# Two-layer transformer trunk with mixed attention and convolutional feed-forward blocks

A Trainium2 kernel in Tile, and a series of changes to it. Each change is traced through the code, then its result is given.

`trunk` keeps the residual stream in four `X` tiles and runs `even` attention, a feed-forward block, `odd` attention and a second feed-forward block, with weight products formed by `mm3` as three matmuls on high and low parts. Weights arrive through `Weights`, whose `ahead` loads and splits unit after unit into the five `wh` and `wl` slots of `wpool`. In `even`, a loop over 32 attention units and a loop over 16 `D_UNITS` issue scores, turns and values, while `Fill` steps generators (`diff_v`, `diff_qk`, `project`) that slip projection products in between. PSUM banks are shared by tag, as `BANKS` lists. Semaphores come from the framework, which orders each access after the conflicting ones issued before it, so the order of issue inside `tc.manual_schedule` decides what a read sees.

## The inputs

The reference program's inputs, by name, type and shape:

~~~text
x: float32 [1, 512, 1024]
ev_pre_g: float32 [1, 1024]
ev_w_in: float32 [1, 1024, 1952]
ev_cq_g: float32 [1, 256]
ev_w_uq: float32 [1, 256, 768]
ev_ckv_g: float32 [1, 128]
ev_w_ukv: float32 [1, 128, 1024]
ev_lam_q1: float32 [1, 64]
ev_lam_k1: float32 [1, 64]
ev_lam_q2: float32 [1, 64]
ev_lam_k2: float32 [1, 64]
ev_subln_g: float32 [1, 128]
ev_w_out: float32 [1, 1024, 1024]
ev_post_g: float32 [1, 1024]
od_pre_g: float32 [1, 1024]
od_w_in: float32 [1, 1024, 3072]
od_w_out: float32 [1, 512, 1024]
od_post_g: float32 [1, 1024]
ffn_pre_g: float32 [2, 1024]
ffn_w_up: float32 [2, 1024, 5632]
ffn_conv_w: float32 [2, 3, 5632]
ffn_conv_b: float32 [2, 5632]
ffn_w_down: float32 [2, 2816, 1024]
ffn_post_g: float32 [2, 1024]
~~~

## The kernel

This version passes the check below. Parts that the changes do not touch are left out, as marked.

~~~python
import math
from contextlib import ExitStack
import numpy as np
import concourse.bass as bass
import concourse.tile as tile
from concourse import mybir
F32 = mybir.dt.float32
F32R = mybir.dt.float32r
BF16 = mybir.dt.bfloat16
AF = mybir.ActivationFunctionType
ALU = mybir.AluOpType
PSUM = bass.MemoryType.PSUM
SYNC = mybir.DependencyInfo(mybir.DependencyClass.Sync, mybir.DependencyReason.DATA)
P = 128
S = 512
D = 1024
NT = S // P
KD = D // P
EPS = 1e-6
BIG = 1e30
FF = 2816
NF = FF // P
HF = NF // 2
LAM_INIT = 0.8 - 0.6 * math.exp(0.0)
WARM = 16
TURN = 4
ORDER = (3, 2, 1, 0)
LATER = (0, 1, 2, 3, 4, 5, 6, 7, 10, 8, 9)
PAIRED = [f for k in range(HF) for f in (k, HF + k)]
TAIL = 4
class Weights:
    def __init__(self, nc, pool, units, depth, raw_pool=None):
        self.nc, self.pool, self.units, self.depth = nc, pool, units, depth
        self.raw_pool = raw_pool or pool
        self.raws, self.made, self.pos = [], [], 0
    def load(self):
        src, w = self.units[len(self.raws)]
        raw = self.raw_pool.tile([P, 1024], F32, tag="wraw", name="wraw", bufs=3)
        self.nc.sync.dma_start(raw[:, :w], src)
        self.raws.append(raw)
# ... lines 41 to 53 left out
    def pair(self):
        return (self.pool.tile([P, 1024], F32R, tag="wh", name="wh"),
                self.pool.tile([P, 1024], F32R, tag="wl", name="wl"))
    def split(self, h, l, raw, w):
        self.nc.scalar.copy(h[:, :w], raw[:, :w])
        self.nc.vector.tensor_tensor(l[:, :w], raw[:, :w], h[:, :w].bitcast(F32), ALU.subtract)
    def ahead(self, n):
        while len(self.made) < min(len(self.units), n):
            self._emit()
    def next(self):
        self.ahead(self.pos + self.depth)
        r = self.made[self.pos]
        self.made[self.pos] = None
        self.pos += 1
        return r
def trunk(tc, A, out):
    nc = tc.nc
    PE, ACT, DVE, POOL = nc.tensor, nc.scalar, nc.vector, nc.gpsimd
    with ExitStack() as top:
        cst = top.enter_context(tc.tile_pool(name="cst", bufs=1))
        glob = top.enter_context(tc.tile_pool(name="glob", bufs=1))
        wpool = top.enter_context(tc.tile_pool(name="wpool", bufs=5))
        chp = top.enter_context(tc.tile_pool(name="chp", bufs=2))
        gap = top.enter_context(tc.tile_pool(name="gap", bufs=1))
        GAP = 24
        def spacer(pool, w):
            POOL.memset(pool.tile([P, w], F32, tag="spacer", name="spacer", bufs=1)[:, 0:1], 0.0)
        pp = top.enter_context(tc.tile_pool(name="pp", bufs=1, space=PSUM))
        BANKS = {"a": 3, "s": 2, "t": 1, "o": 1, "n": 1}
        def bank(tag, name, *shape):
            t = pp.tile([P, S], F32, tag=tag, name=name, bufs=BANKS[tag])
            if not shape:
                return t[:]
            n = math.prod(shape)
            names = "abc"[:len(shape)]
            return t[:, :n].rearrange(f"p ({' '.join(names)}) -> p {' '.join(names)}",
                                      **dict(zip(names, shape)))
        dpool = top.enter_context(tc.tile_pool(name="dram", bufs=1, space=bass.MemoryType.DRAM))
        tc_dram = [dpool.tile([S, D], F32, tag=f"spill{n}", name=f"spill{n}") for n in range(2)]
        X = [glob.tile([P, D], F32, tag=f"X{i}", name=f"X{i}") for i in range(NT)]
        lead = cst.tile([P, 80], F32, tag="lead", name="lead")
        POOL.memset(lead[:, 0:1], 0.0)
        ident = cst.tile([P, P], F32, tag="ident", name="ident")
        epst = cst.tile([P, 4], F32, tag="epst", name="epst")
        mhalf = cst.tile([P, 4], F32, tag="mhalf", name="mhalf")
        spacer(gap, GAP)
        def load_x(i):
            nc.sync.dma_start(X[i][:], A["x"][i * P:(i + 1) * P, :])
        load_x(3)
        zero = chp.tile([P, P], F32, tag="s", name="zero")
        DVE.memset(zero[:], 0.0)
        warm = bank("o", "warm")
        for _ in range(WARM):
            PE.matmul(warm[:, :P], zero[:], zero[:], start=True, stop=True)
        POOL.memset(epst[:], EPS)
        POOL.memset(mhalf[:], -0.5)
        def ffn_units(layer):
            return ([(A["ffn_w_up"][layer, f, z], 1024) for f in range(NF) for z in range(2)]
                    + [lambda n=n: down[layer](n) for n in range(4 * HF)])
# ... lines 113 to 130 left out
        W = Weights(nc, wpool, units, 5)
        def gain(name, row):
            g = glob.tile([P, D], F32, tag="gain", name="gain", bufs=2)
            nc.sync.dma_start(g[:], A[name][row:row + 1, :].partition_broadcast(P))
            return g
        def split(h, l, src):
            ACT.copy(h, src)
            DVE.tensor_tensor(l, src, h.bitcast(F32), ALU.subtract)
        def rstd(ms, more=None):
            n = ms.shape[1]
            v = chp.tile([P, 4], F32, tag="rv", name="rv", bufs=4)
            r = chp.tile([P, 4], F32, tag="rr", name="rr", bufs=4)
            POOL.tensor_tensor(v[:, :n], ms, epst[:, :n], ALU.add)
            if more is not None:
                POOL.tensor_tensor(v[:, :n], v[:, :n], more, ALU.add)
            POOL.tensor_tensor(r[:, :n], v[:, :n], mhalf[:, :n], ALU.pow)
            return r
        def mean_square(src):
            w = src.shape[1]
            junk = chp.tile([P, D], BF16, tag="junk", name="junk", bufs=1)
            ms = chp.tile([P, 1], F32, tag="ms", name="ms", bufs=4)
            ACT.activation(junk[:, :w], src, AF.Square, scale=w ** -0.5, accum_out=ms[:])
            return rstd(ms[:])
        def new_xnT():
            return (glob.tile([P, KD, S], F32R, tag="xh", name="xh"),
                    glob.tile([P, KD, S], F32R, tag="xl", name="xl"))
        def normalise(i, g, xnT, tags, xn=None):
            r = mean_square(X[i][:])
            if xn is None:
                xn = chp.tile([P, D], F32, tag="s", name="xn")
            for c in (slice(0, S), slice(S, D)):
                DVE.scalar_tensor_tensor(xn[:, c], X[i][:, c], r[:, 0:1], g[:, c], ALU.mult, ALU.mult)
            return turned(i, xnT, tags, xn)
        def turned(i, xnT, tags, xn):
            def turn():
                for n, k0 in enumerate((0, 4)):
                    tp = bank(tags[n], "tp", 4, P)
                    for k in range(4):
                        PE.transpose(tp[:, k], xn[:, (k0 + k) * P:(k0 + k + 1) * P], ident[:])
                    d = (slice(None), slice(k0, k0 + 4), slice(i * P, (i + 1) * P))
                    split(xnT[0][d], xnT[1][d], tp)
            return turn
        def part_of(t, ms, n, a, g, between=None, dve_first=False):
# ... lines 174 to 178 left out
            def product():
                DVE.tensor_tensor(o, a, g[:, c], ALU.mult)
            if dve_first:
                product()
            junk = chp.tile([P, D], BF16, tag="junk", name="junk", bufs=1)
            ACT.activation(junk[:, :S], a, AF.Square, scale=D ** -0.5, accum_out=ms[:, n:n + 1])
            if between:
                between()
            if not dve_first:
                product()
        def begin(pool=None, tag="s"):
            return ((pool or chp).tile([P, D], F32, tag=tag, name="t", **({"bufs": 2} if tag in ("z", "sp") else {})),
                    begin_sum())
        def begin_sum():
            return chp.tile([P, 2], F32, tag="ms", name="ms2", bufs=4)
        def residual(i, parts, g, dst=None, at=None):
            t, ms = at or begin()
            last = 0 if parts[1] is None else 1
            for n in (1 - last, last):
                if parts[n] is not None:
                    part_of(t, ms, n, parts[n], g)
            r = rstd(ms[:, 1 - last:2 - last], ms[:, last:last + 1])
            if dst is None:
                DVE.scalar_tensor_tensor(X[i][:], t[:], r[:, 0:1], X[i][:], ALU.mult, ALU.add)
                return t
            store(i, t, r, dst)
        def store(i, t, r, dst):
            for q, c in ((nc.sync, slice(0, S)), (nc.scalar if i == 1 else nc.sync, slice(S, D))):
                DVE.scalar_tensor_tensor(t[:, c], t[:, c], r[:, 0:1], X[i][:, c], ALU.mult, ALU.add)
                q.dma_start(dst[i * P:(i + 1) * P, c], t[:, c])
        def mm3(o, lh, ll, rh, rl, first, last, more=False):
            PE.matmul(o, lh, rh, start=first, stop=False, skip_group_check=more)
            PE.matmul(o, lh, rl, start=False, stop=False, skip_group_check=more)
            PE.matmul(o, ll, rh, start=False, stop=last, skip_group_check=more)
        def skewed(units, fillers=(), every=1):
# ... lines 214 to 223 left out
            for f in fillers:
                f()
        def row_product(acc, terms, first, last, halves=(0, 1)):
            for half in halves:
                c = slice(half * S, half * S + S)
                for n, (lh, ll, wh, wl) in enumerate(terms):
                    mm3(acc[half], lh, ll, wh[:, c], wl[:, c], first and n == 0, last and n == len(terms) - 1)
        def down_weights(layer, sp, g_tile, t2):
# ... lines 232 to 234 left out
            def sub(o, a, b):
                DVE.tensor_tensor(o, a, b, ALU.subtract)
            def add(o, a, b):
                DVE.tensor_tensor(o, a, b, ALU.add)
            def raw(pool, tag, k, c=slice(0, 2 * S)):
                r = pool.tile([P, 1024], F32, tag=tag, name="wraw", bufs=3)
                nc.sync.dma_start(r[:, :c.stop - c.start], src[k, :, c])
                return r
            def unit(n):
                if n < 2 * HF:
# ... lines 245 to 254 left out
                    else:
                        b = held.pop(k)
                        if k == 3:
                            t = glob.tile([P, KD, S], F32, tag="xh", name="t2")
# ... lines 259 to 277 left out
        def ffn(layer, xnT, pending, final):
            with ExitStack() as es:
                fp = es.enter_context(tc.tile_pool(name=f"fp{layer}", bufs=1, reuse_waits="tile"))
                sp = es.enter_context(tc.tile_pool(name=f"fs{layer}", bufs=3, reuse_waits="tile"))
                cw = fp.tile([P, NF, 2, 4], F32, tag="cw", name="cw")
                nc.sync.dma_start(cw[:], A["ffn_conv"][layer])
                g_tile = lambda: (fp.tile([P, 1024], F32R, tag="gh", name="gh", bufs=HF),
                                  fp.tile([P, 1024], F32R, tag="gl", name="gl", bufs=HF))
# ... lines 286 to 303 left out
                def home(key):
                    if key not in homes:
                        pool, tag = {"X": (glob, key), "g": (glob, "gain"), "s": (chp, "s"), "x": (glob, "xl")}[key[0]]
                        if key == "xl":
                            homes[key] = pool.tile([P, KD, S], F32, tag=tag, name="hold")[:].rearrange("p a b -> p (a b)")
                            t2.update({j: homes[key][:, 1024 + j * S:1024 + (j + 1) * S] for j in range(3)})
                        else:
                            homes[key] = pool.tile([P, 1024], F32, tag=tag, name="hold", bufs=2 if key[0] in "gs" else 1)
                    return homes[key]
                whole = {3: "X3", 4: "X2", 5: "X1", 6: "X0", 10: "xl", 0: "g0", 1: "g1", 8: "s0", 9: "s1"}
                parts = {7: ("X3", "X2", "X1"), 2: ("g0", "g1", "s0")}
                def blocks(k):
                    if k in whole:
                        v = home(whole[k])[:].rearrange("p (a b) -> p a b", b=P)
                        return v[:, 1:4:2], v[:, 0:4:2], v[:, 4:6]
                    return [home(n)[:, 768:].rearrange("p (a b) -> p a b", b=P) for n in parts[k]]
                y1 = None
                for n, f in enumerate(PAIRED):
                    y = sp.tile([P, 2, S], F32, tag="y", name="y")
# ... lines 323 to 362 left out
                bk = {(m, s): bank(tags[m][s], "acc") for s in range(2) for m in "dabc"}
                def product(m, s, g, at, w, half, first, last, more=False, part=slice(0, S)):
                    t = slice(at * P, (at + 1) * P)
                    c = slice(half * S + part.start, half * S + part.stop)
                    mm3(bk[m, s][:, part], g[0][:, t], g[1][:, t], w[0][:, c], w[1][:, c], first, last, more)
                later = []
                def split_later():
                    k = LATER[len(later)]
                    g = g_tile()
                    if k in whole:
                        split(g[0][:, :768], g[1][:, :768], home(whole[k])[:, :768])
                    else:
                        vs = [x[:].rearrange("p (a b) -> p a b", b=P) for x in g]
                        for at, src in zip((slice(1, 4, 2), slice(0, 4, 2), slice(4, 6)), hold[k]):
                            split(vs[0][:, at], vs[1][:, at], src)
                    later.append(g)
# ... lines 379 to 390 left out
                uu = sp.tile([P, 2, S], F32, tag="y", name="uu")
# ... lines 392 to 395 left out
                PLAN = {"a": (lambda s: 3 - 2 * s, 0, 0), "b": (lambda s: 5 - s, 0, 1), "c": (lambda s: 2 - 2 * s, 1, 0)}
                def later_product(m, s, n, ws, part=slice(0, S)):
                    at, w, half = PLAN[m]
                    fresh = part.start > 0 and n == HF - TAIL
                    product(m, s, later[n], at(s), ws[w], half, fresh, n == HF - 1, not part.start, part)
                early_q = []
                for n in range(HF - TAIL):
                    ws = [W.next(), W.next()]
                    if len(later) < HF:
                        split_later()
# ... lines 406 to 408 left out
                    if n == 2:
                        g_post = gain("ffn_post_g", layer)
                        if not final:
                            g_next = gain("od_pre_g", 0)
                    if n == 4:
# ... lines 414 to 416 left out
                    if n == 5:
                        for i in ORDER:
                            X[i] = glob.tile([P, D], F32, tag=f"X{i}", name=f"X{i}")
                            nc.sync.dma_start(X[i][:], spill[i * P:(i + 1) * P, :])
                while len(later) < HF:
                    split_later()
                ws = [[W.next(), W.next()] for _ in range(TAIL)]
                nx = None if final else new_xnT()
                turns = []
                if final:
                    with tc.manual_schedule(engines={DVE.engine, ACT.engine, POOL.engine}):
                        def bank_done(m, s, part=slice(0, S)):
                            for n in range(TAIL):
                                later_product(m, s, HF - TAIL + n, ws[n], part)
                            return bk[m, s]
                        def c_half(s, between=None):
                            part_of(*early_q[s], 0, (uu[:, s], bank_done("c", s)), g_post, between)
                            return 2 - 2 * s, early_q[s][0], rstd(early_q[s][1][:, 1:2], early_q[s][1][:, 0:1])
# ... lines 435 to 439 left out
                        r = rstd(ms[:, 0:1], ms[:, 1:2])
                        first = c_half(0)
                        store(3, t, r, out)
                        second = c_half(1, lambda: store(*first, out))
                        t, ms = t1, ms1
                        part_of(t, ms, 0, bank_done("a", 1), g_post, dve_first=True)
                        v = chp.tile([P, 4], F32, tag="rv", name="rv", bufs=4)
                        POOL.tensor_tensor(v[:, 0:1], ms[:, 0:1], epst[:, 0:1], ALU.add)
# ... lines 448 to 458 left out
                        r = chp.tile([P, 4], F32, tag="rr", name="rr", bufs=4)
# ... lines 460 to 462 left out
                def close(i, cs, at=None):
                    turns.append(normalise(i, g_next, nx, "tn", residual(i, cs, g_post, None, at)))
                for s in range(2):
                    for m in "abc":
# ... lines 467 to 470 left out
                        if m == "c":
                            close(2 - 2 * s, ((uu[:, s], bk["c", s]), None), early_q[s])
                        if len(turns) > 1 and s == 1 and m != "c":
                            turns.pop(0)()
                return nx, turns
        def even():
            with ExitStack() as es:
                ap = es.enter_context(tc.tile_pool(name="ea", bufs=1, reuse_waits="tile"))
                dqk = [ap.tile([P, 2, S], F32, tag=f"dqk{h}", name=f"dqk{h}") for h in range(4)]
                dq, dk = [t[:, 0] for t in dqk], [t[:, 1] for t in dqk]
                dv = ap.tile([P, NT, 512], F32, tag="dv", name="dv")
                oM = (ap.tile([P, 4, S], F32R, tag="omh", name="omh"),
                      ap.tile([P, 4, S], F32R, tag="oml", name="oml"))
# ... lines 484 to 490 left out
                sx = es.enter_context(tc.tile_pool(name="sx", bufs=1, reuse_waits="tile"))
                def softmax_negated(ps, table, n):
                    s = sx.tile([P, S], F32, tag="s", name="s", bufs=4)
                    st = sx.tile([P, 4], F32, tag="st", name="st", bufs=6)
                    DVE.tensor_tensor_reduce(out=s[:, :n], in0=ps, in1=table, scale=1.0, scalar=3e38,
                                             op0=ALU.add, op1=ALU.min, accum_out=st[:, 0:1])
                    ACT.activation(s[:, :n], s[:, :n], AF.Exp, bias=st[:, 0:1], scale=-1.0,
                                   accum_out=st[:, 1:2])
                    return s, st
                def diff_qk(h, z):
                    acc = bank("a", "aqk")
                    wh, wl = W.next()
                    for k in range(KD):
                        if k:
                            yield
                        mm3(acc, wh[:, k * P:(k + 1) * P], wl[:, k * P:(k + 1) * P],
                            xh[:, k], xl[:, k], k == 0, k == KD - 1)
                    if z == 0:
                        ACT.activation(dq[h], acc, AF.Copy, scale=-0.125)
                    else:
                        DVE.tensor_copy(dk[h], acc)
                def diff_v(tiles):
                    accs = [bank("a", "av") for _ in tiles]
                    for k in range(KD):
                        wh, wl = wv[k // 2]
                        c = slice((k % 2) * 512, (k % 2 + 1) * 512)
                        for a, i in zip(accs, tiles):
                            if k or i != tiles[0]:
                                yield
                            t = slice(i * P, (i + 1) * P)
                            mm3(a, xh[:, k, t], xl[:, k, t], wh[:, c], wl[:, c], k == 0, k == KD - 1)
                    DVE.tensor_copy(dv[:, tiles[0]], accs[0])
                    ACT.copy(dv[:, tiles[1]], accs[1])
                class Fill:
                    def __init__(self, *parts):
                        self.parts = list(parts)
                    def __call__(self, n):
                        for _ in range(n):
                            if self.parts and next(self.parts[0], True):
                                self.parts.pop(0)
                    def end(self):
                        self(1000)
                everything = {PE.engine, DVE.engine, ACT.engine, POOL.engine}
                alibi, subg, neglam = [], [], []
                def tables():
                    for n in range(2):
                        alibi.append(chp.tile([P, 2, S], F32, tag="s", name="alibi"))
                        nc.scalar.dma_start(alibi[n][:], A["alibi"][:, 2 * n:2 * n + 2])
                    nc.scalar.dma_start(dv[:, 0], A["mla_mask"])
                    t = chp.tile([P, S], F32, tag="junk", name="small", bufs=1)
# ... lines 541 to 543 left out
                    v = chp.tile([P, 8], F32, tag="lam", name="lam", bufs=1)
# ... lines 545 to 554 left out
                D_UNITS = [(h, i) for h in range(4) for i in ORDER]
                def d_score(m):
                    h, i = D_UNITS[m]
                    w = (i + 1) * P
                    if i == ORDER[0]:
                        dens[h] = sx.tile([P, 6, NT], F32, tag="den", name="den", bufs=2)
                    s_ps = [bank("s", "sps") for _ in range(2)]
                    for z in range(2):
                        r = slice(z * 64, (z + 1) * 64)
                        PE.matmul(s_ps[z][:, :w], dq[h][r, i * P:(i + 1) * P], dk[h][r, :w], start=True, stop=True)
                    d_s[m] = [softmax_negated(s_ps[z][:, :w], alibi[h // 2][:, h % 2, 384 - i * P:], w)
                              for z in (1, 0)]
                def d_combine(m):
                    h, i = D_UNITS[m]
                    w = (i + 1) * P
                    (s2, st2), (s1, st1) = d_s[m]
                    v = dens[h][:, :, i:i + 1]
                    DVE.reciprocal(v[:, 0], st2[:, 1:2])
                    DVE.scalar_tensor_tensor(v[:, 1], v[:, 0], st1[:, 1:2], neglam[0], ALU.mult, ALU.mult)
                    DVE.scalar_tensor_tensor(s1[:, :w], s2[:, :w], v[:, 1], s1[:, :w], ALU.mult, ALU.add)
                    DVE.reciprocal(v[:, 2], st1[:, 1:2])
                    d_s[m] = s1
                with ExitStack() as e1:
                    mp = e1.enter_context(tc.tile_pool(name="em", bufs=1, reuse_waits="tile"))
                    mq = [mp.tile([P, S], F32, tag=f"mq{h}", name=f"mq{h}") for h in range(8)]
                    mk = [mp.tile([P, S], F32, tag=f"mk{h}", name=f"mk{h}") for h in range(8)]
                    mv = mp.tile([P, NT, 512], F32, tag="mv", name="mv")
# ... lines 582 to 584 left out
                    with ExitStack() as e2:
                        cp = e2.enter_context(tc.tile_pool(name="ec", bufs=1, reuse_waits="tile"))
                        cgain = cp.tile([P, 384], F32, tag="cgain", name="cgain")
                        rtab = cp.tile([P, NT, 2, 32], F32, tag="rtab", name="rtab")
                        qtab = cp.tile([P, 2, S], F32, tag="qtab", name="qtab")
                        cT = [o[:, :3] for o in oM]
                        wc = [W.next() for _ in range(4)]
                        nc.sync.dma_start(cgain[:, :256], A["ev_cq_g"][0:1, :].partition_broadcast(P))
                        nc.sync.dma_start(cgain[:, 256:], A["ev_ckv_g"][0:1, :].partition_broadcast(P))
                        nc.sync.dma_start(rtab[:], A["rope_tok"])
                        nc.sync.dma_start(qtab[:], A["rope_q"])
                        for i in ORDER:
# ... lines 597 to 604 left out
                            ctok = cp.tile([P, 4, P], F32, tag="ctok", name="ctok", bufs=2)
                            cf = ctok[:].rearrange("p a b -> p (a b)")
                            ra = cp.tile([P, 2, 32], F32, tag="ra", name="ra", bufs=2)
# ... lines 608 to 618 left out
                            for k in range(4):
                                PE.transpose(tp[:, k], ctok[:, k], ident[:])
                            split(cT[0][:, :, t], cT[1][:, :, t], tp[:, 0:3])
                            ACT.copy(mk[0][64:128, t], tp[64:128, 3])
# ... lines 623 to 626 left out
                        ch, cl = cT
                        uq = [W.next() for _ in range(2)]
                        kvh, kvl = W.next()
                        for p2 in range(4):
                            for z in range(2):
# ... lines 632 to 642 left out
                            mm3(acc[:], kvh[:, p2 * P:(p2 + 1) * P], kvl[:, p2 * P:(p2 + 1) * P],
                                ch[:, 2], cl[:, 2], True, True)
                            ACT.copy(he[0:64, :], acc[0:64, :])
                            ACT.copy(ho[64:128, :], acc[64:128, :])
                            i = p2
                            t = slice(i * P, (i + 1) * P)
                            acc = bank("a", "auv")
                            mm3(acc[:], ch[:, 2, t], cl[:, 2, t], kvh[:, 512:], kvl[:, 512:], True, True)
                            ACT.copy(mv[:, i], acc[:])
                    sc = e1.enter_context(tc.tile_pool(name="esc", bufs=1, reuse_waits="tile"))
                    M_UNITS = [(p2, i, z) for p2 in range(4) for i in range(NT) for z in range(2)]
                    M = len(M_UNITS)
                    off = (0, 512, 896, 1152, 1280)
                    m_s, pts = {}, {}
                    def m_score(n):
                        p2, i, z = M_UNITS[n]
                        h, w = 2 * p2 + z, (i + 1) * P
                        s_ps = bank("s", "sps")
                        PE.matmul(s_ps[:, :w], mq[h][:, i * P:(i + 1) * P], mk[h][:, :w], start=True, stop=True)
                        m_s[n] = softmax_negated(s_ps[:, :w], dv[:, 0, 384 - i * P:], w)
                    def m_scale(n):
                        w = (M_UNITS[n][1] + 1) * P
                        s, st = m_s[n]
                        DVE.reciprocal(st[:, 2:3], st[:, 1:2])
                        DVE.tensor_scalar(s[:, :w], s[:, :w], st[:, 2:3], None, ALU.mult)
                    def m_turn(n):
                        p2, i, z = M_UNITS[n]
                        s, _ = m_s.pop(n)
                        if i == 0:
                            pts[p2, z] = sc.tile([P, 1280], F32, tag="pt", name="pt", bufs=3)
                        pt = pts[p2, z]
                        tp = bank("tn"[z], "tpp", 4, P)
                        for j in range(i + 1):
                            PE.transpose(tp[:, j], s[:, j * P:(j + 1) * P], ident[:])
                        for j in range(0, i + 1, 2):
                            n = min(2, i + 1 - j)
# ... lines 679 to 687 left out
                    def m_values(p2):
                        o = bank("o", "o")
                        for j in range(NT):
                            for y in range(2):
                                h = 2 * p2 + y
                                PE.matmul(o[y * 64:(y + 1) * 64, j * P:], mv[:, j, h * 64:(h + 1) * 64],
                                          pts[p2, y][:, off[j]:off[j + 1]], start=(j == 0), stop=(j == NT - 1))
                        return o
                    W.depth = 1
                    wv = [W.next() for _ in range(4)]
                    assert len(W.made) == 13
                    made = {2: 14, 21: 15, 25: 16, 29: 17}
                    fill = Fill(diff_v((3, 2)), diff_v((1, 0)), *[diff_qk(h, z) for h in range(1, 4) for z in range(2)])
                    o = None
                    with tc.manual_schedule(engines=everything):
                        for n in range(M + 2):
# ... lines 704 to 714 left out
                            else:
                                d_score(m)
                            if n % 8 == 2 and n > 8:
                                o = m_values(n // 8 - 1)
                            fill(1 if n < M else 3)
                            if n % 8 == 3 and n > 8:
                                split(oM[0][:, n // 8 - 1], oM[1][:, n // 8 - 1], o)
                            if n in made:
                                W.ahead(made[n])
                        o = m_values(3)
                sc = es.enter_context(tc.tile_pool(name="esd", bufs=1, reuse_waits="tile"))
                spacer(sc, 32)
                oD = (sc.tile([P, 4, S], F32R, tag="odh", name="odh"),
                      sc.tile([P, 4, S], F32R, tag="odl", name="odl"))
                g_post, g_next = gain("ev_post_g", 0), gain("ffn_pre_g", 0)
                wx = es.enter_context(tc.tile_pool(name="ewx", bufs=2, reuse_waits="tile"))
                spacer(wx, 64)
                W2 = Weights(nc, wx, [(A["ev_w_out"][k], 1024) for k in range(3)], 3, wpool)
                W2.depth = 1
                make = W2.pair
                def pair():
                    if len(W2.made) < 2:
                        return make()
                    return [ap.tile([P, D], F32R, tag=f"dqk{n}", name="wo") for n in range(2)]
                W2.pair = pair
                def d_turn(m):
                    h, i = D_UNITS[m]
                    s = d_s.pop(m)
                    tp = bank("t", "tpp", 4, P)
                    for j in range(i + 1):
                        PE.transpose(tp[:, j], s[:, j * P:(j + 1) * P], ident[:])
                    pt = sc.tile([P, 4, P], F32, tag="pt", name="pt", bufs=3)
                    (ACT.copy if i % 2 else DVE.tensor_copy)(pt[:, :i + 1], tp[:, :i + 1])
                    d_pt[m] = pt
                def d_value(m):
                    h, i = D_UNITS[m]
                    if i == ORDER[0]:
                        otoks[h] = sc.tile([P, NT, P], F32, tag="otok", name="otok2", bufs=2)
                    pt = d_pt.pop(m)
                    o = bank("o", "o", P)
                    for j in range(i + 1):
                        PE.matmul(o[:], pt[:, j], dv[:, j, h * P:(h + 1) * P], start=(j == 0), stop=(j == i))
                    v, otok = dens[h][:, :, i:i + 1], otoks[h]
                    DVE.tensor_scalar(otok[:, i], o[:], v[:, 2], None, ALU.mult)
                    jk = sc.tile([P, P], BF16, tag="jk", name="jk")
                    ACT.activation(jk[:], otok[:, i], AF.Square, scale=P ** -0.5, accum_out=v[:, 3])
                    d_r[m] = rstd(v[:, 3])
                def d_norm(m):
                    h, i = D_UNITS[m]
                    o = otoks[h][:, i]
                    DVE.scalar_tensor_tensor(o, o, d_r.pop(m)[:, 0:1], subg[0], ALU.mult, ALU.mult)
                def d_finish(h):
                    tp = bank("n" if h < 3 else "t", "tpo", NT, P)
                    for i in range(NT):
                        PE.transpose(tp[:, i], otoks[h][:, i], ident[:])
                    split(oD[0][:, h], oD[1][:, h], tp.rearrange("p a b -> p (a b)"))
                def normed(i, r, t):
                    for c in (slice(0, S), slice(S, D)):
                        DVE.scalar_tensor_tensor(t[:, c], X[i][:, c], r[:, 0:1], g_next[:, c], ALU.mult, ALU.mult)
                BANK = {3: "aa", 2: "an", 1: "ss", 0: "aa"}
                accs, wout = {}, {}
                def project(i, half, part):
                    q = slice(i * P, (i + 1) * P)
                    c = slice(half * S, half * S + S)
                    if i not in accs:
                        accs[i] = [bank(tag, "ao") for tag in BANK[i]]
                    o = (oM, oD)[part]
                    for k in range(4):
                        if k:
                            yield
                        if 4 * part + k not in wout:
                            wout[4 * part + k] = W.next()
                        wh, wl = wout[4 * part + k]
                        mm3(accs[i][half], o[0][:, k, q], o[1][:, k, q], wh[:, c], wl[:, c],
                            part == 0 and k == 0, part == 1 and k == 3)
                N = len(D_UNITS)
                early = [(i, half) for i in (3, 2, 1) for half in range(2)]
                fill.parts += [project(*e, 0) for e in early]
                made = {3: (W, 18), 5: (W, 19), 6: (W2, 1), 7: (W, 20), 8: (W2, 2), 9: (W, 21), 10: (W2, 3),
                        11: (W, 22), 13: (W, 23), 15: (W, 24)}
                quota = [0, 0] + [5] * 2 + [4] * 8 + [3] * 4 + [4] * 3
                norms, turns = [], []
                with tc.manual_schedule(engines=everything):
                    W.ahead(17)
                    split(oM[0][:, 3], oM[1][:, 3], o)
                    for m in range(2, N + 3):
# ... lines 801 to 808 left out
                        if m < N:
                            d_score(m)
                        n = quota[m]
                        fill(n - n // 2)
                        if m - 2 < N:
                            d_value(m - 2)
                        if (m - 3) % 4 == 3 and m > 3 and m < N + 2:
                            d_finish((m - 3) // 4)
                        fill(n // 2)
                        if m in made:
                            w, k = made[m]
                            w.ahead(k)
                            if w is W2:
                                wout[k - 1] = w.next()
                    fill.end()
                    d_finish(3)
                    for n, i in enumerate(ORDER):
                        t, ms = begin() if n < 2 else (ap.tile([P, D], F32, tag=f"dqk{n}", name="t"), begin_sum())
                        for half in range(2):
                            for part in range(2):
                                if part or (i, half) not in early:
                                    Fill(project(i, half, part)).end()
                            if half == 0:
                                part_of(t, ms, 0, accs[i][0], g_post, dve_first=True)
                                if n > 1:
                                    turns.pop(0)()
# ... lines 835 to 848 left out
                def turn_next():
                    turns[0]()
                    normed(i, r, t)
                return nx, [turn_next, turns[1]]
        def odd(xnT, pending):
            xh, xl = xnT
            with ExitStack() as es:
                ap = es.enter_context(tc.tile_pool(name="oa", bufs=1, reuse_waits="tile"))
                cq = [ap.tile([P, S], F32, tag=f"cq{u}", name=f"cq{u}") for u in range(6)]
                ck = [ap.tile([P, S], F32, tag=f"ck{u}", name=f"ck{u}") for u in range(6)]
                cv = ap.tile([P, NT, 256], F32, tag="cv", name="cv")
                cv12 = ap.tile([P, 4, 512], F32, tag="cv12", name="cv12")
                tab12 = ap.tile([P, 2, 4, P], F32, tag="tab12", name="tab12")
                nc.scalar.dma_start(tab12[:], A["dil_tab12"])
                oS = (ap.tile([P, 2, S], F32R, tag="osh", name="osh"),
                      ap.tile([P, 2, S], F32R, tag="osl", name="osl"))
                ob = ap.tile([P, 4, 4, 66], F32, tag="ob", name="ob")
                on = ap.tile([P, NT, 4, 66], F32, tag="on", name="on")
                sb = es.enter_context(tc.tile_pool(name="sb", bufs=1, reuse_waits="tile"))
                sq, sk = [[t[:, u] for u in range(2)] for t in (sb.tile([P, 2, S], F32, tag="sq", name="sq"),
                                                                sb.tile([P, 2, S], F32, tag="sk", name="sk"))]
                sv = sb.tile([P, NT, 256], F32, tag="sv", name="sv")
                smask = sb.tile([P, S], F32, tag="smask", name="smask")
                tri = sb.tile([P, 2, P], F32R, tag="tri", name="tri")
                trif = sb.tile([P, 2, P], F32, tag="z", name="trif", bufs=2)
# ... lines 874 to 876 left out
                def proj_T(dst, scale, permuted, on_act):
                    acc = bank("a", "apt")
                    wh, wl = W.next()
                    for k in range(KD):
                        mm3(acc[:], wh[:, k * P:(k + 1) * P], wl[:, k * P:(k + 1) * P],
# ... lines 882 to 890 left out
                def proj_V(dst):
                    ws = [W.next() for _ in range(2)]
                    def tile_V(i):
                        t = slice(i * P, (i + 1) * P)
                        a = bank("a", "apv")
                        for k in range(KD):
                            wh, wl = ws[k // 4]
                            c = slice((k % 4) * 256, (k % 4 + 1) * 256)
                            mm3(a[:, :256], xh[:, k, t], xl[:, k, t], wh[:, c], wl[:, c], k == 0, k == KD - 1)
                        if i % 2:
                            DVE.tensor_copy(dst[:, i], a[:, :256])
                        else:
                            ACT.copy(dst[:, i], a[:, :256])
                    return tile_V
                ws = [W.next() for _ in range(4)]
                for i in ORDER:
# ... lines 907 to 914 left out
                    st = sb.tile([P, 512], F32, tag="sp", name="vst", bufs=2)
# ... lines 916 to 926 left out
                def sb_scores(u):
                    zs = [sb.tile([P, 1280], F32, tag="z", name="z", bufs=2) for _ in range(2)]
# ... lines 929 to 940 left out
                    for z in zs:
                        sp = sb.tile([P, 1280], F32, tag="sp", name="sp", bufs=2)
# ... lines 943 to 946 left out
                def sb_softplus(z, sp):
                    ACT.activation(sp[:], sp[:], AF.Ln, bias=1.0)
                    DVE.tensor_tensor(sp[:], z[:], sp[:], ALU.max)
                def sb_weights(z, sp):
                    sh = sb.tile([P, 1280], F32R, tag="sh", name="sh")
                    sl = sb.tile([P, 1280], F32R, tag="sl", name="sl")
# ... lines 953 to 965 left out
                def sb_values(u, a, o):
                    for j in range(NT):
                        for n in range(2):
                            h = 2 * u + n
                            PE.matmul(o[n * 64:(n + 1) * 64, j * P:], sv[:, j, h * 64:(h + 1) * 64],
                                      a[n][:, off[j]:off[j + 1]], start=(j == 0), stop=(j == NT - 1))
# ... lines 972 to 987 left out
                def score12(hp, rp):
                    def f(_):
                        zp = [bank("s", "z12", 2, 2, P) for _ in range(2)]
                        s = sb.tile([P, 2, 2, 2, P], F32, tag="z", name="s12", bufs=2)
                        nm = sb.tile([P, 2, 2], F32, tag="nm12", name="nm12", bufs=2)
# ... lines 993 to 1013 left out
                def turn12(hp, rp):
                    def f(s):
                        pt = sb.tile([P, 2, 2, 2, P], F32, tag="sp", name="pt12", bufs=2)
# ... lines 1017 to 1049 left out
                oG = [[ap.tile([P, S], F32R, tag=f"cq{2 + 2 * n + k}", name="og") for k in range(2)] for n in range(2)]
                st0 = ap.tile([P, 2, NT, 4], F32, tag="st0", name="st0")
                wt = ap.tile([P, 2, NT, 4], F32, tag="wt", name="wt")
                tab0 = sb.tile([P, 4, 256], F32, tag="sh", name="tab0")
                nc.sync.dma_start(tab0[:], A["dil_tab0"])
                span0 = {i: (max(0, i - 1), (i + 1 - max(0, i - 1)) * P) for i in range(NT)}
                def score0(i):
                    def f(_):
                        j0, w = span0[i]
                        z = [bank("s", "z0", 2, 256) for _ in range(2)]
                        s = sb.tile([P, 4, 256], F32, tag="z", name="s0", bufs=2)
# ... lines 1061 to 1076 left out
                def turn0(i):
                    def f(s):
                        w = span0[i][1]
                        pt = sb.tile([P, 4, 256], F32, tag="sp", name="pt0", bufs=2)
# ... lines 1081 to 1086 left out
                        mn = sb.tile([P, 4], F32, tag="mn", name="mn", bufs=2)
                        dn = sb.tile([P, 2, 4], F32, tag="dn", name="dn", bufs=2)
# ... lines 1089 to 1100 left out
                def value0(i):
                    def f(pt):
# ... lines 1103 to 1109 left out
                        m = [ap.tile([P, 4, 64], F32, tag=f"ck{2 + 2 * n + i % 2}", name=f"m{n}") for n in range(2)]
# ... lines 1111 to 1116 left out
                def merged(i):
                    def f(m):
                        tp = bank("t", "tpo", 2, P)
                        for k in range(2):
                            PE.transpose(tp[:, k], m[:, k * P:(k + 1) * P], ident[:])
                        q = slice(i * P, (i + 1) * P)
                        for k in range(2):
                            split(oG[0][k][:, q], oG[1][k][:, q], tp[:, k])
                    return f
                W2 = Weights(nc, None, [(A["od_w_out"][k], 1024) for k in range(2)], 2, wpool)
                homes = [[(sb, "sq"), (sb, "sk")], [(sb, "sv"), (ap, "tab12")]]
                W2.pair = lambda: [pool.tile([P, D], F32R, tag=tag, name="wo") for pool, tag in homes.pop(0)]
# ... lines 1129 to 1135 left out
                def normed(i, r, t):
                    for c in (slice(0, S), slice(S, D)):
                        DVE.scalar_tensor_tensor(t[:, c], X[i][:, c], r[:, 0:1], g_next[:, c], ALU.mult, ALU.mult)
# ... lines 1139 to 1162 left out
                def turn_next():
                    turns[0]()
                    normed(i, r, t)
# ... lines 1166 to 1177 left out
    def cols(w, n):
        k, c = w.shape
        return w.reshape(k // P, P, c // n, n).transpose(2, 1, 0, 3).reshape(c // n, P, (k // P) * n)
    def rows(w, n):
        k, c = w.shape
        return w.reshape(k // P // n, n, P, c).transpose(0, 2, 1, 3).reshape(k // P // n, P, n * c)
# ... lines 1184 to 1243 left out
def kernel(**inputs):
# ... lines 1245 to 1248 left out
    A = {n: nc.dram_tensor(f"in_{n}", v.shape, mybir.dt.from_np(v.dtype), kind="ExternalInput").ap()
         for n, v in arrays.items()}
    out = nc.dram_tensor("out_0_dram", (S, D), F32, kind="ExternalOutput").ap()
# ... lines 1252 to 1256 left out
~~~

## The check

Each version is built for the chip and then run in the instruction-level simulator with its race detector on. The run must end, and the outputs must be finite and agree with the reference within bounds. A version can fail by a data race (a PSUM bank conflict among them), a semaphore race, a deadlock, NaN or inf, wrong values, a read of memory that it has not written, or a refusal by the build. The simulator fills memory that was never written with NaN and refuses most reads of bytes that still belong to an earlier tile. Tile gives a tile its slot at its first write; tiles of one tag take their slots in the order in which the code first writes them, while other ready work may be reordered; a deadlock over slots is found when the kernel is built.

## Change 1, to the kernel above

This one passes the check and is taken as given; a later change starts from it.

~~~diff
--- before.py
+++ after.py
@@ -723,12 +723,10 @@
                                 W.ahead(made[n])
                         o = m_values(3)
                 sc = es.enter_context(tc.tile_pool(name="esd", bufs=1, reuse_waits="tile"))
-                spacer(sc, 32)
                 oD = (sc.tile([P, 4, S], F32R, tag="odh", name="odh"),
                       sc.tile([P, 4, S], F32R, tag="odl", name="odl"))
                 g_post, g_next = gain("ev_post_g", 0), gain("ffn_pre_g", 0)
                 wx = es.enter_context(tc.tile_pool(name="ewx", bufs=2, reuse_waits="tile"))
-                spacer(wx, 64)
                 W2 = Weights(nc, wx, [(A["ev_w_out"][k], 1024) for k in range(3)], 3, wpool)
                 W2.depth = 1
                 make = W2.pair
~~~

## Change 2, to the kernel above

~~~diff
--- before.py
+++ after.py
@@ -501,10 +501,9 @@
                     acc = bank("a", "aqk")
                     wh, wl = W.next()
                     for k in range(KD):
-                        if k:
-                            yield
                         mm3(acc, wh[:, k * P:(k + 1) * P], wl[:, k * P:(k + 1) * P],
                             xh[:, k], xl[:, k], k == 0, k == KD - 1)
+                        yield
                     if z == 0:
                         ACT.activation(dq[h], acc, AF.Copy, scale=-0.125)
                     else:
~~~

The change makes `diff_qk` yield after each of its `KD` products, the last included, so that its copy into `dq[h]` or `dk[h]` is issued on a further resumption. Two things are to be checked: whether both copies for a head are issued before the first `d_score` that reads them, and whether each `W.ahead` finds `wh` and `wl` slots whose last readers are issued earlier.

`Fill.__call__` makes one `next` per step and pops a generator on the step that ends it. The first block gives 32 steps, then 3 at each of `n` = 32 and 33: 38. The two `diff_v` parts end on their 16th steps and use 32. `diff_qk` now yields 8 times, so it takes 9 steps, with the copy on the ninth: `diff_qk(1, 0)` has steps 33 to 41 and `diff_qk(1, 1)` steps 42 to 50.

`quota` gives 5 at `m` = 2 and 5 at `m` = 3, which ends at step 48. `dq[1]` is copied at step 41, but `diff_qk(1, 1)` stands at its seventh product. `D_UNITS[4]` is (1, 3), and `d_score(4)` comes before the `fill` calls of `m` = 4.

`wh` and `wl` have five slots, so `W.ahead(20)` at `m` = 7 needs unit 14 released; its last product is step 49, at `m` = 4, so the slots hold. The scores of `d_score(4)` read `dk[1]`, the second half of `dqk1`, while its `DVE.tensor_copy` is still unissued, and there is no write to wait for.

Verdict: it reads memory that it has not written, or goes out of bounds.

Result: the version read memory that it had not written, or went out of bounds.

~~~text
RuntimeError: Attempt to read data for sbuf tensor dqk1_114 (id: 17) accessed memory that's uninitialized
~~~

## Change 3, on top of change 1

~~~diff
--- before.py
+++ after.py
@@ -75,7 +75,7 @@
         wpool = top.enter_context(tc.tile_pool(name="wpool", bufs=5))
         chp = top.enter_context(tc.tile_pool(name="chp", bufs=2))
         gap = top.enter_context(tc.tile_pool(name="gap", bufs=1))
-        GAP = 24
+        GAP = 32
         def spacer(pool, w):
             POOL.memset(pool.tile([P, w], F32, tag="spacer", name="spacer", bufs=1)[:, 0:1], 0.0)
         pp = top.enter_context(tc.tile_pool(name="pp", bufs=1, space=PSUM))
@@ -501,10 +501,9 @@
                     acc = bank("a", "aqk")
                     wh, wl = W.next()
                     for k in range(KD):
-                        if k:
-                            yield
                         mm3(acc, wh[:, k * P:(k + 1) * P], wl[:, k * P:(k + 1) * P],
                             xh[:, k], xl[:, k], k == 0, k == KD - 1)
+                        yield
                     if z == 0:
                         ACT.activation(dq[h], acc, AF.Copy, scale=-0.125)
                     else:
@@ -515,18 +514,20 @@
                         wh, wl = wv[k // 2]
                         c = slice((k % 2) * 512, (k % 2 + 1) * 512)
                         for a, i in zip(accs, tiles):
-                            if k or i != tiles[0]:
-                                yield
                             t = slice(i * P, (i + 1) * P)
                             mm3(a, xh[:, k, t], xl[:, k, t], wh[:, c], wl[:, c], k == 0, k == KD - 1)
+                            yield
                     DVE.tensor_copy(dv[:, tiles[0]], accs[0])
                     ACT.copy(dv[:, tiles[1]], accs[1])
                 class Fill:
                     def __init__(self, *parts):
                         self.parts = list(parts)
                     def __call__(self, n):
-                        for _ in range(n):
-                            if self.parts and next(self.parts[0], True):
+                        while n and self.parts:
+                            try:
+                                next(self.parts[0])
+                                n -= 1
+                            except StopIteration:
                                 self.parts.pop(0)
                     def end(self):
                         self(1000)
@@ -778,13 +779,12 @@
                         accs[i] = [bank(tag, "ao") for tag in BANK[i]]
                     o = (oM, oD)[part]
                     for k in range(4):
-                        if k:
-                            yield
                         if 4 * part + k not in wout:
                             wout[4 * part + k] = W.next()
                         wh, wl = wout[4 * part + k]
                         mm3(accs[i][half], o[0][:, k, q], o[1][:, k, q], wh[:, c], wl[:, c],
                             part == 0 and k == 0, part == 1 and k == 3)
+                        yield
                 N = len(D_UNITS)
                 early = [(i, half) for i in (3, 2, 1) for half in range(2)]
                 fill.parts += [project(*e, 0) for e in early]
~~~

The change sets `GAP` to 32, moves the yields of `diff_qk`, `diff_v` and `project` behind their products, and makes `Fill` count only resumptions that reach a yield. Two things are to be checked: whether the copies into `dq[h]` and `dk[h]` precede every `d_score` that reads them, and whether the copies into `dv` fall before the first `d_value`, the one into `dv[:, 0]` after the last `m_score`.

The new `Fill.__call__` lowers `n` only when `next` reaches a yield, and leaves its loop as soon as `n` is 0. With a yield behind every product, one counted step is one product, and the copies after the last yield run only when a later step resumes the generator. The first block counts 32 + 3 + 3 = 38 steps, and `quota` adds 5 at `m` = 2 and 5 at `m` = 3: 48. The products of `diff_v` (16 + 16), `diff_qk(1, 0)` (8) and `diff_qk(1, 1)` (8) are also 48. Step 48 therefore issues the last product for `dk[1]` and stops ahead of `DVE.tensor_copy(dk[h], acc)`.

At `m` = 4, `d_score(4)` is issued before `fill(n - n // 2)`. `D_UNITS[4]` is (1, 3), so its matmuls read `dk[1]`, half of tile `dqk1`, with no write issued. `dq[1]` was copied at step 41.

The second `diff_v` copies into `dv` at step 33, in `n` = 32, one step later than in the version it starts from. That is still behind the scores that read the mask in `dv[:, 0]` and ahead of `d_value(0)` at `m` = 2. The unwritten `dk[1]` decides.

Verdict: it reads memory that it has not written, or goes out of bounds.

Result: the version read memory that it had not written, or went out of bounds.

~~~text
RuntimeError: Attempt to read data for sbuf tensor dqk1_114 (id: 17) accessed memory that's uninitialized
~~~

## Change 4, to the kernel above

~~~diff
--- before.py
+++ after.py
@@ -792,7 +792,7 @@
                 fill.parts += [project(*e, 0) for e in early]
                 made = {3: (W, 18), 5: (W, 19), 6: (W2, 1), 7: (W, 20), 8: (W2, 2), 9: (W, 21), 10: (W2, 3),
                         11: (W, 22), 13: (W, 23), 15: (W, 24)}
-                quota = [0, 0] + [5] * 2 + [4] * 8 + [3] * 4 + [4] * 3
+                quota = [0, 0, 5, 6] + [4] * 8 + [3] * 7
                 norms, turns = [], []
                 with tc.manual_schedule(engines=everything):
                     W.ahead(17)
~~~

The change rewrites `quota`, giving `fill` one more step at `m` = 3 and one fewer at each of the last three values of `m`. Two things are to be checked: whether each `dq[h]` and `dk[h]` is written before the `d_score` that reads it, and whether the early `project` steps take their `a`, `n` and `s` banks only after the earlier holders' last reads are issued.

`diff_qk` ends on its eighth step, which issues the copy. The first block gives 38 steps, of which the two `diff_v` parts use 32, so the six `diff_qk` parts end at steps 40, 48, 56, 64, 72 and 80. The new `quota` reaches 49 after `m` = 3, 65 after `m` = 7 and 81 after `m` = 11. Heads 1, 2 and 3 are first read by `d_score(4)`, `d_score(8)` and `d_score(12)` and need 48, 64 and 80, so each pair of copies is issued with one step to spare.

The early `project` parts own steps 81 to 104. Their `a` banks are first written at steps 81, 85 and 89, after the last `aqk` copy at step 80. `accs[2]` is created at step 89, in the first `fill` of `m` = 14, ahead of `d_finish(2)`, which uses the only `n` bank. A slot is taken at the first write, and `accs[2][1]` is first written at step 93, in `m` = 15, behind that `split`. The `s` banks are taken at steps 97 and 101, in `m` = 17 and 18, after the reads of `d_score(15)`. `fill.end()` issues steps 103 and 104.

Verdict: it passes the check.

Result: the version passed the check.

## Change 5, to the kernel above

~~~diff
--- before.py
+++ after.py
@@ -780,13 +780,12 @@
                         accs[i] = [bank(tag, "ao") for tag in BANK[i]]
                     o = (oM, oD)[part]
                     for k in range(4):
-                        if k:
-                            yield
                         if 4 * part + k not in wout:
                             wout[4 * part + k] = W.next()
                         wh, wl = wout[4 * part + k]
                         mm3(accs[i][half], o[0][:, k, q], o[1][:, k, q], wh[:, c], wl[:, c],
                             part == 0 and k == 0, part == 1 and k == 3)
+                        yield
                 N = len(D_UNITS)
                 early = [(i, half) for i in (3, 2, 1) for half in range(2)]
                 fill.parts += [project(*e, 0) for e in early]
~~~

The change moves the `yield` in `project` from before each product but the first to after every product, so each generator needs one more resumption to finish. Two things are to be checked: whether every early `project` product is issued before the part 1 products that accumulate onto the same bank, and whether the weights in `wout` are taken in unit order with slots free for each `W.ahead`.

The six early `project` parts now yield four times each and take five steps, 81 to 110. `quota` sums to 66, so step 104 closes `m` = 18, and `fill.end()`, with up to 1000 calls, runs the other six before `for n, i in enumerate(ORDER)`. The part 1 products come from `Fill(project(i, half, part)).end()` in that loop and start nothing, since `start` needs `part == 0 and k == 0`. Matmuls complete in program order (the Trainium skill, TensorE: Matmul & The Clock Gate). The `a` banks are first written at steps 81, 86 and 91, after the last `aqk` copy at step 80, the `n` bank at step 96, after `d_finish(2)` at `m` = 14, and the `s` banks at steps 101 and 106, after `d_score(15)`, so each sum starts in a free bank.

`wout[0]` to `wout[2]` come from `W2` at `m` = 6, 8 and 10. `diff_qk` takes units 13 to 18 of `W`, step 84 takes unit 19 for `wout[3]`, and `project(3, 0, 1)` takes 20 to 23. With five slots, units 19 to 23 follow 14 to 18, whose products end at steps 48, 56, 64, 72 and 80, in `m` = 3, 5, 7, 9 and 11. Their `W.ahead` calls stand at `m` = 7, 9, 11, 13 and 15, so every slot is free.

Verdict: it passes the check.

Result: the version passed the check.
